# A change to a kernel

A Trainium2 kernel in Tile for eight cores. Each change is traced through the code before it is run; then its result is given, and at the end why.

## The inputs

From the reference program:

~~~python
D_MODEL = 2048
BATCH = 1
SEQ = 256
DEPTH = 1
N_HEADS = 8
HEAD_DIM = 128
N_KV_HEADS = 2
ATTN_WIDTH = N_HEADS * HEAD_DIM
KV_WIDTH = N_KV_HEADS * HEAD_DIM
IDX_HEADS = 16
IDX_DIM = 64
TOPK_MAX = 256
Q_BLOCK = 128
N_BUCKETS = 32
MAX_DISTANCE = 128
POOL_WINDOWS = (2, 4, 8, 16)
N_POOL_GROUPS = 4
POOL_WIDTH = 1024
POOL_GROUP = POOL_WIDTH // N_POOL_GROUPS
PEER_HEADS = 8
PEER_KEYS = 128
PEER_QDIM = 256
PEER_TOPK = 16
N_EXPERTS = PEER_KEYS * PEER_KEYS
PEER_CHUNK = 128
EPS = 1e-6
NEG = -1e30
SPLITS = (ATTN_WIDTH, KV_WIDTH, KV_WIDTH, IDX_HEADS * IDX_DIM, IDX_DIM, IDX_HEADS, POOL_WIDTH, D_MODEL, D_MODEL)
IN_WIDTH = sum(SPLITS)
kernel_name = 'hybrid_dsa_pool_peer_block'
_drawn_inputs = setup_float32
def setup_float32(seed: int = 0) -> dict:
    key = jax.random.key(0)
    ks = jax.random.split(key, 20)
    f32 = jnp.float32
    nrm = lambda k, shape, s: jax.random.normal(k, shape, f32) * s
    return {
        'x': nrm(ks[0], (BATCH, SEQ, D_MODEL), 1.0),
        'c': nrm(ks[1], (BATCH, D_MODEL), 1.0),
        'w_ada': nrm(ks[2], (DEPTH, D_MODEL, 6 * D_MODEL), 0.5 * D_MODEL ** -0.5),
        'b_ada': nrm(ks[3], (DEPTH, 6 * D_MODEL), 0.01),
        'g_norm1': 1.0 + nrm(ks[4], (DEPTH, D_MODEL), 0.05),
        'g_norm2': 1.0 + nrm(ks[5], (DEPTH, D_MODEL), 0.05),
        'w_in': nrm(ks[6], (DEPTH, D_MODEL, IN_WIDTH), D_MODEL ** -0.5),
        'g_q': 1.0 + nrm(ks[7], (DEPTH, HEAD_DIM), 0.05),
        'g_k': 1.0 + nrm(ks[8], (DEPTH, HEAD_DIM), 0.05),
        'rel_bias': nrm(ks[9], (N_BUCKETS, N_HEADS), 0.5),
        'pool_w': nrm(ks[10], (DEPTH, N_POOL_GROUPS, POOL_GROUP, POOL_GROUP), POOL_GROUP ** -0.5),
        'pool_scale': 1.0 + nrm(ks[11], (DEPTH, POOL_WIDTH), 0.05),
        'w_attn_br': nrm(ks[12], (DEPTH, ATTN_WIDTH, D_MODEL), ATTN_WIDTH ** -0.5),
        'w_pool_br': nrm(ks[13], (DEPTH, POOL_WIDTH, D_MODEL), POOL_WIDTH ** -0.5),
        'w_out': nrm(ks[14], (DEPTH, D_MODEL, D_MODEL), D_MODEL ** -0.5),
        'w_peer_q': nrm(ks[15], (DEPTH, D_MODEL, PEER_HEADS * PEER_QDIM), D_MODEL ** -0.5),
        'peer_keys': nrm(ks[16], (DEPTH, PEER_HEADS, 2, PEER_KEYS, PEER_QDIM // 2), (PEER_QDIM // 2) ** -0.5),
        'peer_u': nrm(ks[17], (DEPTH, N_EXPERTS, D_MODEL), D_MODEL ** -0.5),
        'peer_v': nrm(ks[18], (DEPTH, N_EXPERTS, D_MODEL), PEER_HEADS ** -0.5),
    }
def setup_float32(seed=0):
    import zlib
    import numpy as np
    out = dict(_drawn_inputs(seed))
    spreads = {}
    factors = {'b_ada': 5.24,
     'g_norm1': 4.403,
     'g_norm2': 15.885,
     'g_q': 8.0,
     'g_k': 8.0,
     'rel_bias': 3.022,
     'pool_scale': 6.214}
    for name, (base, spread) in spreads.items():
        noise = np.random.default_rng([zlib.crc32(name.encode()), seed]).standard_normal(out[name].shape)
        drawn = base * np.exp(spread * noise) if base else spread * noise
        out[name] = __import__('jax').numpy.asarray(drawn.astype(out[name].dtype))
    for name, factor in factors.items():
        out[name] = (out[name] * factor).astype(out[name].dtype)
    return out
def setup_inputs():
    return {k: jnp.asarray(v).astype(jnp.bfloat16) for k, v in setup_float32(0).items()}
~~~

## The kernel

This version passes the check below. Parts that the changes do not touch are left out, as marked.

~~~python
import math
import ml_dtypes
import numpy as np
import concourse.bass as bass
from concourse import mybir
F32 = mybir.dt.float32
BF16 = mybir.dt.bfloat16
U32 = mybir.dt.uint32
ALU = mybir.AluOpType
ACTF = mybir.ActivationFunctionType
AX = mybir.AxisListType
GROUPS = [list(range(8))]
EPS = 1e-6
ZP = 272
DEPTH = 4
def input_shard_spec():
    c = ("core_a", "core_b", "hbm")
    return {
        "w_attn_br": (None, None, c),
        "w_pool_br": (None, None, c),
        "w_out": (None, None, c),
        "w_peer_q": (None, None, c),
# ... lines 23 to 29 left out
def _bucket(dist):
    n = np.maximum(dist, 0)
    nf = np.maximum(n, 1).astype(np.float32)
    large = 16 + (np.log(nf / np.float32(16)) / math.log(8) * 16).astype(np.int32)
    return np.where(n < 16, n, np.minimum(large, 31))
# ... lines 35 to 53 left out
def kernel(tc, ins, outs):
# ... lines 55 to 63 left out
    toep_d = nc.dram_tensor("toep_scratch", [1, 512], BF16)
    pid = nc.sync.partition_id()
    vpid = nc.vector.partition_id()
    apid = nc.scalar.partition_id()
    from contextlib import ExitStack, nullcontext
    with ExitStack() as es:
        P = es.enter_context(tc.tile_pool(name="persist", bufs=1))
        W = es.enter_context(tc.tile_pool(name="work", bufs=2))
        PS = es.enter_context(tc.tile_pool(name="ps", bufs=3, space=bass.MemoryType.PSUM))
        FI = es.enter_context(tc.tile_pool(name="fi", bufs=2, space=bass.MemoryType.PSUM))
        TU = es.enter_context(tc.tile_pool(name="tu", bufs=2, space=bass.MemoryType.PSUM))
        TR = es.enter_context(tc.tile_pool(name="tr", bufs=1, space=bass.MemoryType.PSUM))
        def mmt():
            return PS.tile([128, 512], F32, name="mm", tag="mm")
        def fit():
            return FI.tile([128, 512], F32, name="fi", tag="fi")
        def p(name, shape, dt=F32):
            return P.tile(shape, dt, name=name)
        def f256(name, shape=(128, 256)):
            return W.tile(list(shape), F32, name=name, tag="f256", bufs=7)
        def g256(name, shape=(128, 256)):
            return W.tile(list(shape), F32, name=name, tag="g256", bufs=3)
        R = es.enter_context(tc.tile_pool(name="overlay", bufs=1))
        sizes = {F32: 4, BF16: 2, U32: 4}
        mid = [92672]
        def ov(off, name, shape, dt=F32, bufs=1):
            return R.tile(shape, dt, name=name, offset=off, bufs=bufs)
        def md(name, shape, dt=F32):
            n = int(np.prod(shape[1:])) * sizes[dt]
            t = ov(mid[0], name, shape, dt)
            mid[0] += -(-n // 32) * 32
            assert mid[0] <= 119296, mid[0]
            return t
        def after(d, op):
            tc.add_manual_dep(
                d.ins, op.ins.name,
                mybir.DependencyInfo(mybir.DependencyClass.Sync, mybir.DependencyReason.DATA),
                reason="behind an exchange",
            )
        bulkq = []
        def bulk(out, in_):
            with tc.issue_after(bulkq[-1].ins) if bulkq else nullcontext():
                d = nc.sync.dma_start(out=out, in_=in_)
            if len(bulkq) >= DEPTH:
                tc.add_manual_dep(
                    d.ins, bulkq[-DEPTH].ins.name,
                    mybir.DependencyInfo(mybir.DependencyClass.Sync, mybir.DependencyReason.DATA),
                    reason="bounded load queue",
                )
            bulkq.append(d)
        def bulk_j(dst, src, n=4):
            m = dst.shape[1] // n
            for i in range(n):
                bulk(dst[:, i * m : i * m + m, :], src[:, i * m : i * m + m, :])
        m1_all = p("m1_all", [128, 8, 4])
        EB = 143872
# ... lines 120 to 129 left out
        ) as cc:
            sems = iter(cc.sems)
            def bcast(dst, src, **kw):
                s = next(sems)
                n0 = len(nc.cur_bb.bb.instructions)
                inc = cc.remote_dma_broadcast_einops(dst, src, remote_sem=s, **kw)
                trig = nc.cur_bb.bb.instructions[-1]
                assert len(nc.cur_bb.bb.instructions) > n0
                cc.wait_inc(s, inc, acquire=[dst])
                return trig
            c_sb = p("c_sb", [128, 16], BF16)
            nc.sync.dma_start(out=c_sb[:], in_=ins["c"][0].rearrange("(p j) -> p j", j=16))
            x_nat = ov(68096, "x_nat", [128, 2, 2048], BF16)
            for t in range(2):
# ... lines 144 to 151 left out
            ones = p("ones", [128, 128])
            nc.vector.memset(ones[:], 1.0)
            epsc = p("epsc", [128, 1])
            nc.vector.memset(epsc[:], EPS)
            ioti = W.tile([128, 128], mybir.dt.int32, name="ioti", tag="sw")
            nc.gpsimd.iota(ioti[:], pattern=[[1, 128]], base=0, channel_multiplier=0)
            iot8 = p("iot8", [128, 128, 8], BF16)
            nc.gpsimd.tensor_copy(iot8[:], ioti[:].unsqueeze(2).to_broadcast([128, 128, 8]))
            wada = ins["w_ada"][0].rearrange("(p j) c -> p j c", j=16)
            def load_ada(m, t):
                bulk_j(t, wada[:, :, bass.ds(pid * 256 + 2048 * m, 256)])
                return t
            def ada_buf(i):
                return ov(76288 + 8192 * (i % 2), f"ada{i}", [128, 16, 256], BF16)
            oh = p("oh", [32, 512], BF16)
            nc.gpsimd.dma_start(out=oh[:], in_=onehot_d[:, :])
            relb = p("relb", [32, 1], BF16)
            with nc.allow_non_contiguous_dma(reason="one column"):
                nc.gpsimd.dma_start(out=relb[:], in_=ins["rel_bias"][:, :])
            prow = p("prow", [128, 128], BF16)
            nc.vector.memset(prow[:], 0.0)
            bada = ins["b_ada"][0].rearrange("(m c) -> m c", m=6)
            for h in range(2):
                nc.sync.dma_start(out=prow[h * 6 : h * 6 + 6, :], in_=bada[:, bass.ds(pid * 256 + 128 * h, 128)])
            nc.gpsimd.dma_start(out=prow[12:28, :], in_=ins["g_norm1"][0].rearrange("(j p) -> j p", p=128))
            nc.gpsimd.dma_start(out=prow[30:31, :], in_=ins["pool_scale"][:, :])
            nc.gpsimd.dma_start(out=prow[31:32, :], in_=ins["g_q"][:, :])
            nc.gpsimd.dma_start(out=prow[32:33, :], in_=ins["g_k"][:, :])
            nc.sync.dma_start(
                out=prow[28:30, :], in_=ins["g_norm2"][0].rearrange("(j p) -> j p", p=128)[bass.ds(pid * 2, 2), :]
            )
            adas = {0: load_ada(0, ada_buf(0)), 1: load_ada(1, ada_buf(1))}
            win = ins["w_in"][0].rearrange("(j p) c -> p j c", p=128)
            wi = ov(16384, "wi", [128, 16, 208], BF16)
            bulk(wi[:, :, 128:208], win[:, :, 2560:2640])
            bulk_j(wi[:, :, 0:128], win[:, :, bass.ds(pid * 128 + 1536, 128)])
            n_m1 = len(bulkq) - 2
            pair = p("pair", [128, 2])
            nc.sync.dma_start(out=pair[64:80, :], in_=pair_d[bass.ds(pid, 1), :, :].rearrange("o p c -> (o p) c"))
            wq = ov(23040, "wq", [128, 16, 256], BF16)
            wv = ov(31232, "wv", [128, 16, 256], BF16)
            bulk_j(wq[:, :, 128:256], win[:, :, bass.ds((pid // 4) * 128 + 1024, 128)])
            bulk_j(wv[:, :, 0:128], win[:, :, bass.ds((pid // 4) * 128 + 1280, 128)])
            bulk_j(wq[:, :, 0:128], win[:, :, bass.ds(pid * 128, 128)])
            bulk_j(wv[:, :, 128:256], win[:, :, bass.ds(pid * 128 + 2640, 128)])
            with tc.issue_after(bulkq[-1].ins):
                pw = p("pw", [128, 2, 128], BF16)
                nc.sync.dma_start(out=pw[:], in_=ins["pool_w"][0, 0].rearrange("(t p) e -> p t e", p=128))
                cau = p("cau", [64, 128])
                for hf in range(2):
                    for t in range(2):
                        nc.sync.dma_start(
                            out=cau[hf * 32 + t * 16 : hf * 32 + t * 16 + 16, :],
                            in_=causal_d[bass.ds(pid * 16 + 128 * t, 16), hf * 128 : hf * 128 + 128],
                        )
                sel = p("sel", [128, 2, 96])
                nc.sync.dma_start(out=sel[:], in_=sel_d[:, :].rearrange("p (t q) -> p t q", t=2))
                band = md("band", [128, 2, 256])
                nc.sync.dma_start(out=band[:], in_=band_d[bass.ds(pid, 1), :, :].rearrange("o (t p) c -> p (o t) c", p=128))
            uview = ins["peer_u"][0].rearrange("(b p) d -> p b d", p=128)
            uns = {}
            def load_u(b):
                uns[b] = W.tile([128, 2048], BF16, name="un", tag="un", bufs=4)
                for i in range(2):
                    bulk(uns[b][:, i * 1024 : i * 1024 + 1024], uview[:, b, i * 1024 : i * 1024 + 1024])
            wg = ov(43520, "wg", [128, 16, 512], BF16)
            bulk_j(wg[:, :, 0:256], win[:, :, bass.ds(pid * 256 + 3664, 256)])
            bulk_j(wg[:, :, 256:512], win[:, :, bass.ds(pid * 256 + 5712, 256)])
            wab = ov(119296, "wab", [128, 8, 256], BF16)
            wpb = ov(123392, "wpb", [128, 8, 256], BF16)
            wo = ov(127488, "wo", [128, 16, 256], BF16)
            wpq = ov(135680, "wpq", [128, 16, 256], BF16)
            bulk_j(wpb, ins["w_pool_br"][0].rearrange("(k p) c -> p k c", p=128), 2)
            bulk_j(wab, ins["w_attn_br"][0].rearrange("(k p) c -> p k c", p=128), 2)
            bulk_j(wo, ins["w_out"][0].rearrange("(k p) c -> p k c", p=128))
            n_mk = len(bulkq) - 4
            adas[2] = load_ada(2, ada_buf(2))
            adas[4] = load_ada(4, ov(16384, "ada4", [128, 16, 256], BF16))
            adas[3] = load_ada(3, ov(24576, "ada3", [128, 16, 256], BF16))
            kn = p("kn", [128, 2, 128], BF16)
            bulk(kn, ins["peer_keys"][0, 0].rearrange("t n d -> n t d"))
            bulk_j(wpq, ins["w_peer_q"][0].rearrange("(k p) c -> p k c", p=128))
            for b in range(3):
                load_u(b)
            n_z = len(bulkq) - 6
            cf = p("cf", [128, 16])
            cf_act = nc.scalar.activation(cf[:], c_sb[:], ACTF.Silu)
            warm = p("warm", [128, 1])
            with tc.issue_after(cf_act.ins):
                nc.scalar.activation(warm[:], ones[:, 0:1], ACTF.Sqrt)
            cs = p("cs", [128, 16, 2], BF16)
            nc.vector.tensor_copy(cs[:, :, 0], cf[:])
            nc.vector.tensor_sub(cs[:, :, 1], cf[:], cs[:, :, 0])
            mod = p("mod", [128, 12])
            lastmm = [None]
            def ada_part(ms, ps):
                for m in ms:
                    for h in range(2):
                        o = (h * 6 + m) * 2
                        for j in range(16):
                            lastmm[0] = nc.tensor.matmul(
                                ps[:, o : o + 2], adas[m][:, j, h * 128 : h * 128 + 128], cs[:, j, :],
                                start=(j == 0), stop=(j == 15),
                            )
                lo, n = min(ms), len(ms)
                psv = ps[:, 0:24].rearrange("p (h m u) -> p h m u", h=2, m=6)[:, :, lo : lo + n, :]
                dst = mod[:].rearrange("p (h m) -> p h m", h=2)[:, :, lo : lo + n]
                bb = pt[:, 0:12].rearrange("p (h m) -> p h m", h=2)[:, :, lo : lo + n]
                tmp = W.tile([128, 2, n], F32, name="adat", tag="adat")
                nc.vector.tensor_tensor(tmp[:], bb, psv[:, :, :, 0], ALU.add)
                nc.vector.tensor_add(dst, tmp[:], psv[:, :, :, 1])
            junk = ov(59904, "junk", [128, 2048], BF16)
            ssx = p("ssx", [128, 3])
            junk2 = ov(64000, "junk2", [128, 2048], BF16)
            nc.scalar.activation(junk[:], x_nat[:, 0, :], ACTF.Square, accum_out=ssx[:, 0:1])
            nc.vector.tensor_tensor_reduce(
                junk2[:, 0:1024], x_nat[:, 1, 0:1024], x_nat[:, 1, 0:1024], 1.0, 0.0, ALU.mult, ALU.add,
                accum_out=ssx[:, 1:2],
            )
            nc.scalar.activation(junk2[:, 1024:2048], x_nat[:, 1, 1024:2048], ACTF.Square, accum_out=ssx[:, 2:3])
            nc.vector.tensor_add(ssx[:, 1:2], ssx[:, 1:2], ssx[:, 2:3])
            rst = p("rst", [128, 2])
            nc.vector.tensor_scalar(rst[:], ssx[:, 0:2], 1.0 / 2048, EPS, ALU.mult, ALU.add)
            nc.scalar.activation(rst[:], rst[:], ACTF.Sqrt)
            nc.vector.reciprocal(rst[:], rst[:])
            rbp = mmt()
            for t in range(2):
                dg = W.tile([128, 128], F32, name="dg", tag="dg")
# ... lines 280 to 283 left out
            pt_ps = TR.tile([128, 128], BF16, name="trp", tag="tr")
# ... lines 285 to 295 left out
            trow = W.tile([1, 512], BF16, name="trow", tag="eq", bufs=1)
# ... lines 297 to 299 left out
            def keep_warm(anchor, n):
                ps = fit()
                with tc.issue_after(anchor.ins):
                    for i in range(n):
                        nc.tensor.matmul(ps[:], identb[:], iot8[:, 0:64, :], start=True, stop=True)
# ... lines 305 to 320 left out
            for h in range(2):
                am = W.tile([128, 1], F32, name="am", tag="am")
                am_op = nc.vector.tensor_tensor(am[:], a1ps[h][:, 0:1], pt[:, h * 6 + 1 : h * 6 + 2], ALU.add)
                m1_copy = nc.vector.tensor_tensor(m1[:, 2 * h + 1 : 2 * h + 2], a1ps[h][:, 1:2], am[:], ALU.add)
            after(bulkq[n_m1], am_op)
            m1_trig = bcast(m1_all[:], m1[:], repeat="R p f -> S p R f")
            bias = md("bias", [128, 2, 256], BF16)
# ... lines 328 to 334 left out
            for j0 in range(0, 16, 4):
                tp = TU.tile([128, 4, 256], BF16, name="trx", tag="tu")
                with tc.issue_after(ada_last.ins if j0 > 8 else ada0_last.ins) if j0 >= 8 else nullcontext():
                    for j in range(4):
                        for t in range(2):
# ... lines 340 to 342 left out
                            )
                with tc.issue_after(m1_copy.ins) if j0 >= 8 else nullcontext():
                    nc.vector.tensor_tensor(
                        xh[:, j0 : j0 + 4, :], tp[:], rb[:].unsqueeze(1).to_broadcast([128, 4, 256]), ALU.mult
# ... lines 347 to 355 left out
            for j in range(16):
# ... lines 357 to 359 left out
                t32 = f256("t32")
                eng = nc.gpsimd if j % 2 else nc.vector
                t32_last = eng.tensor_scalar(t32[:], xh[:, j, :], a1[:, j : j + 1], sh1[:, j : j + 1], ALU.mult, ALU.add)
                nc.vector.tensor_sub(hl[:, j, :], t32[:], hh[:, j, :])
# ... lines 364 to 366 left out
            for i in range(16 + lag):
                for src, j in ((hh, i), (hl, i - lag)):
                    if 0 <= j < 16:
                        f, l = src is hh and j == 0, src is hl and j == 15
                        with tc.issue_after(prev.ins) if prev else nullcontext():
                            nc.tensor.matmul(ik_ps[0:80, 0:256], wi[:, j, 128:208], src[:, j, :], start=f, stop=l)
                            idx_last = nc.tensor.matmul(iq_ps[:, 0:256], wi[:, j, 0:128], src[:, j, :], start=f, stop=l)
# ... lines 374 to 380 left out
            iw_ps = TR.tile([128, 2, 2], F32, name="iwp", tag="tr")
# ... lines 382 to 401 left out
            def emit_u(b, anchor, split=True, act_after=None):
                ut_b = ov(4096 * b, f"uT{b}", [128, 16, 128], BF16)
                for half in range(2):
                    tp = TU.tile([128, 8, 128], BF16, name="tru", tag="tu")
                    with tc.issue_after(anchor.ins):
                        for k in range(8):
                            kk = half * 8 + k
                            last = nc.tensor.transpose(tp[:, k, :], uns[b][:, kk * 128 : kk * 128 + 128], identb[:])
                    dst = ut_b[:, half * 8 : half * 8 + 8, :]
                    if half and split:
                        nc.vector.tensor_copy(dst, tp[:])
                    else:
                        with tc.issue_after(act_after.ins) if act_after else nullcontext():
                            nc.scalar.copy(dst, tp[:])
                uT[b] = ut_b
                return last
            uT = {}
            def colmajor(wt, c0, srcs):
                ps = fit()
                n = len(srcs) * 16
                i = 0
                for j in range(16):
                    for src in srcs:
                        lastmm[0] = nc.tensor.matmul(
                            ps[:, 0:256], wt[:, j, c0 : c0 + 128], src[:, j, :], start=(i == 0), stop=(i == n - 1)
                        )
                        i += 1
                return ps
            rn_act = [None]
            norm_mm = [None]
            def head_norm(ps, n, i, name, nps, anchor=None, act_anchor=None):
                raw = md(f"{name}r", [128, n])
                gcol = p(f"gcol{i}", [128, 1])
                nc.vector.tensor_scalar_mul(gcol[:], pt[:, 31 + i : 32 + i], 1.0 if i else 128 ** -0.5)
                nc.scalar.activation(raw[:], ps[:, 0:n], ACTF.Copy, scale=gcol[:])
                sq = g256("sq")
                nc.scalar.activation(sq[:, 0:n], ps[:, 0:n], ACTF.Square)
                with tc.issue_after(anchor.ins) if anchor else nullcontext():
                    norm_mm[0] = nc.tensor.matmul(nps[:, 0:n], ones[:], sq[:, 0:n], start=True, stop=True)
                rn = g256("rn")
                with tc.issue_after(act_anchor.ins) if act_anchor else nullcontext():
                    rn_act[0] = nc.scalar.activation(
                        rn[:, 0:n], nps[:, 0:n], ACTF.Abs_reciprocal_sqrt, bias=epsc[:], scale=1.0 / 128
# ... lines 445 to 469 left out
            def select_matmuls(anchor):
                for i in range(4):
                    hf, t = i // 2, i % 2
                    with tc.issue_after(anchor.ins):
                        last = nc.tensor.matmul(
                            sc_ps[0:64, 0:128], sel[:, t, 32 - 32 * hf : 96 - 32 * hf],
                            sc_all[:, t, hf * 128 : hf * 128 + 128], start=(i == 0), stop=(i == 3),
                        )
                return last
            q_ps = fit()
            q_half = None
            for i in range(32):
                src, j = (hh, hl)[i % 2], i // 2
                with tc.issue_after((q_half or kv_last).ins) if i in (0, 16) else nullcontext():
                    q_last = nc.tensor.matmul(
                        q_ps[:, 0:256], wq[:, j, 0:128], src[:, j, :], start=(i == 0), stop=(i == 31)
# ... lines 486 to 492 left out
            def pool_part(t):
                ps = fit()
                for j in range(16):
                    last = nc.tensor.matmul(
                        ps[:, 0:128], hh[:, j, t * 128 : t * 128 + 128], wv[:, j, 128:256],
                        start=(j == 0), stop=(j == 15),
                    )
                plf_ps.append(ps)
                return last
            with tc.issue_after(q_last.ins):
# ... lines 503 to 515 left out
            tpx = TU.tile([128, 2, 256], BF16, name="trxo", tag="tu")
# ... lines 517 to 526 left out
            for i in range(8):
                nc.vector.max(m8[:, i, :], cur[:])
                if i < 7:
                    nxt = W.tile([64, 128], F32, name="scw", tag="f256", bufs=7)
                    mr_op = nc.vector.match_replace(nxt[:], m8[:, i, :], cur[:], -3.0e38)
                    cur = nxt
            after(bulkq[n_mk], mr_op)
            both = p("both", [32, 64])
            thr0 = p("thr0", [32, 1])
# ... lines 536 to 560 left out
            def gate(i, anchor, act_after=None):
                with tc.issue_after(anchor.ins):
                    ps = colmajor(wg, i * 128, (hh,))
                gate_last.append(lastmm[0])
                with tc.issue_after(act_after.ins) if act_after else nullcontext():
                    gate_act[0] = nc.scalar.activation(sg[:, i, :], ps[:, 0:256], ACTF.Tanh, scale=0.5)
            v_sb = md("v_sb", [128, 2, 128], BF16)
            tpv = TR.tile([128, 2, 128], BF16, name="trv", tag="tr")
# ... lines 569 to 582 left out
            for t in range(2):
                ps = lps[t]
                lg = f256("lg")
                mx = W.tile([128, 1], F32, name="mx", tag="mx")
# ... lines 587 to 593 left out
                sm = W.tile([128, 1], F32, name="sm", tag="sm")
                pe_act = nc.scalar.activation(pe[:], lg[:], ACTF.Exp, bias=mx[:], accum_out=sm[:])
                pes.append((pe, sm))
            gate(0, lg_last, pe_act)
            gate(1, gate_last[0], pe_act)
            pTs = md("pTs", [128, 2, 256], BF16)
            for t in range(2):
                pe, sm = pes[t]
                nc.vector.reciprocal(sm[:], sm[:])
                pb = W.tile([128, 256], BF16, name="pb", tag="pb")
                nc.vector.tensor_scalar_mul(pb[:], pe[:], sm[:])
                tp = TR.tile([128, 2, 128], BF16, name="trp2", tag="tr")
# ... lines 606 to 644 left out
        ) as cc:
# ... lines 646 to 648 left out
            for dh in range(2):
# ... lines 650 to 653 left out
                        ps[:, 0:256], wpb[:, k, dh * 128 : dh * 128 + 128], pl_all[:, k, :], start=(k == 0), stop=(k == 7)
                    )
                t1 = f256("t1m")
                nc.vector.scalar_tensor_tensor(t1[:], sg[:, 2 + dh, :], 1.0, ps[:, 0:256], ALU.add, ALU.mult)
                t1s.append(t1)
            for dh in range(2):
                ps = mmt()
                for k in range(8):
                    y_last = nc.tensor.matmul(
                        ps[:, 0:256], wab[:, k, dh * 128 : dh * 128 + 128], o_all[:, k, :], start=(k == 0), stop=(k == 7)
                    )
                t2 = f256("t2m")
                nc.vector.scalar_tensor_tensor(t2[:], sg[:, dh, :], 1.0, ps[:, 0:256], ALU.add, ALU.mult)
                mg_add = nc.vector.tensor_add(mg[:, dh, :], t2[:], t1s[dh][:])
                mg_trig = bcast(mg_all[:, dh], mg[:, dh, :], repeat="R p t -> S p R t")
            with tc.issue_after(y_last.ins):
                ada_part([2], fit())
                ada_part([4], fit())
            keep_warm(lastmm[0], 6)
            gth = p("gth", [128, 2])
            nc.vector.tensor_scalar_mul(gth[:], modv[:, :, 2], 0.5)
            x1 = ov(EB, "x1", [128, 2, 256])
            zh = ov(EB + 11264, "zh", [128, 2, ZP], BF16)
            sqs = []
            a2 = p("a2", [128, 2])
            nc.vector.scalar_tensor_tensor(a2[:], modv[:, :, 4], 1.0, pt[:, 28:30], ALU.add, ALU.mult)
            wps = [mmt(), mmt()]
            def wo_part(h, dh):
                for k in range(8):
                    last = nc.tensor.matmul(
                        wps[h][:, 0:256], wo[:, k * 2 + dh, h * 128 : h * 128 + 128], mg_all[:, dh, k, :],
                        start=(dh + k == 0), stop=(dh * 8 + k == 15),
                    )
                return last
            wo_last = wo_part(0, 0)
            with tc.issue_after(wo_last.ins):
                wo_last = wo_part(1, 0)
            with tc.issue_after(wo_last.ins):
                ada_part([3], fit())
            with tc.issue_after(mg_add.ins):
                nc.vector.memset(zh[:, :, 256:ZP], 0.0)
                nc.vector.tensor_copy(zh[:, :, 256], modv[:, :, 3])
            wo_last = lastmm[0]
            for h in range(2):
                with tc.issue_after(wo_last.ins):
                    wo_last = wo_part(h, 1)
                ps = wps[h]
                nc.vector.scalar_tensor_tensor(
                    x1[:, h, :], ps[:, 0:256], gth[:, h : h + 1], xo[:, h, :], ALU.mult, ALU.add
                )
                nc.scalar.activation(zh[:, h, 0:256], x1[:, h, :], ACTF.Copy, scale=a2[:, h : h + 1])
                bcast(zh_all[:, h], zh[:, h, :], repeat="R p t -> S p R t")
                sq = f256("sq2")
                sq_act = nc.scalar.activation(sq[:], x1[:, h, :], ACTF.Square)
                sqs.append(sq)
            ss_ps = mmt()
            for h in range(2):
                nc.tensor.matmul(ss_ps[0:1, 0:256], ones[:, 0:1], sqs[h][:], start=(h == 0), stop=(h == 1))
            ss_snd = ov(EB + 9728, "ss_snd", [1, 256])
            after(bulkq[n_z], sq_act)
            nc.vector.tensor_copy(ss_snd[:], ss_ps[0:1, 0:256])
            bcast(ss_all[:], ss_snd[:], repeat="R p t -> S (R p) t")
            pqT = ov(EB + 3072, "pqT", [128, 2, 256])
            with tc.issue_after(sq_act.ins):
                nc.scalar.activation(warm[:], epsc[:], ACTF.Abs_reciprocal_sqrt)
            kT = p("kT", [128, 2, 128])
            tpk = TU.tile([128, 2, 128], BF16, name="trk", tag="tu")
            with tc.issue_after(wo_last.ins):
                for i in range(2):
                    nc.tensor.transpose(tpk[:, i, :], kn[:, i, :], identb[:])
            with tc.issue_after(sq_act.ins):
                nc.scalar.copy(kT[:], tpk[:])
            x1_ps = fit()
            for t in range(2):
                for h in range(2):
                  with tc.issue_after(wo_last.ins):
                    nc.tensor.transpose(
                        x1_ps[:, t * 256 + h * 128 : t * 256 + h * 128 + 128], x1[:, h, t * 128 : t * 128 + 128], ident
                    )
            x1t = ov(EB + 5120, "x1t", [128, 2, 256])
            nc.scalar.copy(x1t[:], x1_ps[:].rearrange("p (t c) -> p t c", t=2))
            pps = [mmt(), mmt()]
            def pq_part(h, i):
                for r in range(8):
                    last = nc.tensor.matmul(
                        pps[i][:, 0:257], wpq[:, r * 2 + h, i * 128 : i * 128 + 128], zh_all[:, h, r, 0:257],
                        start=(h + r == 0), stop=(h * 8 + r == 15),
                    )
                return last
            pq_part(0, 0)
            pq_part(0, 1)
            pq_last = pq_part(1, 0)
            r2_ps = fit()
            r2_mm = nc.tensor.matmul(r2_ps[:, 0:256], ones[0:8, :], ss_all[:], start=True, stop=True)
            r2 = ov(EB + 8704, "r2", [128, 256])
            nc.scalar.activation(r2[:], r2_ps[:, 0:256], ACTF.Abs_reciprocal_sqrt, bias=epsc[:], scale=1.0 / 2048)
            with tc.issue_after(r2_mm.ins):
                pq_last = pq_part(1, 1)
            for i in range(2):
                ps = pps[i]
                nc.vector.tensor_tensor(pqT[:, i, :], ps[:, 0:256], r2[:], ALU.mult)
                bc = W.tile([128, 1], F32, name="bc", tag="bc")
                nc.vector.tensor_copy(bc[:], ps[:, 256:257])
                nc.vector.tensor_scalar_add(pqT[:, i, :], pqT[:, i, :], bc[:])
            ls_snd = ov(EB + 7168, "ls_snd", [16, 3, 256], BF16)
            for t in range(2):
                ps = mmt()
                for i in range(2):
                    nc.tensor.matmul(
                        ps[:, i * 128 : i * 128 + 128], pqT[:, i, t * 128 : t * 128 + 128], kT[:, i, :],
                        start=True, stop=True,
                    )
                sb = f256("sub", [128, 2, 128])
                nc.scalar.copy(sb[:], ps[:, 0:256].rearrange("p (i n) -> p i n", i=2))
                v16 = W.tile([128, 2, 16], F32, name="v16", tag="v16")
                i16 = W.tile([128, 2, 16], U32, name="i16", tag="i16")
                s2s = []
                for i in range(2):
                    nc.vector.max(v16[:, i, 0:8], sb[:, i, :])
                for i in range(2):
                    s2 = W.tile([128, 128], F32, name="sw", tag="sw")
                    nc.vector.match_replace(s2[:], v16[:, i, 0:8], sb[:, i, :], -3.0e38)
                    s2s.append(s2)
                for i in range(2):
                    nc.vector.max(v16[:, i, 8:16], s2s[i][:])
# ... lines 779 to 788 left out
                b16 = W.tile([128, 16], F32, name="b16", tag="b16")
                p16 = W.tile([128, 16], U32, name="p16", tag="p16")
# ... lines 791 to 796 left out
                ab = W.tile([128, 2, 16], U32, name="ab", tag="ab")
                nc.vector.tensor_scalar(ab[:, 0, :], p16[:], 4, None, ALU.logical_shift_right)
                nc.vector.tensor_scalar(ab[:, 1, :], p16[:], 15, None, ALU.bitwise_and)
                abf = W.tile([128, 2, 16], F32, name="abf", tag="abf")
                nc.vector.tensor_copy(abf[:], ab[:])
                i16f = W.tile([128, 2, 16], F32, name="i16f", tag="i16f")
                nc.vector.tensor_copy(i16f[:], i16[:])
                lst = W.tile([128, 3, 16], BF16, name="lst", tag="lst")
                eq = W.tile([128, 2, 16, 16], F32, name="eq", tag="eq", bufs=1)
                nc.vector.tensor_tensor(
                    eq[:], abf[:].unsqueeze(3).to_broadcast([128, 2, 16, 16]), iota16[:], ALU.is_equal
                )
                nc.vector.tensor_tensor(
                    eq[:], eq[:], i16f[:].unsqueeze(2).to_broadcast([128, 2, 16, 16]), ALU.mult
                )
                with nc.allow_low_precision(reason="whole numbers below 128"):
                    nc.vector.reduce_sum(lst[:, 0:2, :], eq[:], axis=AX.X)
                nb = W.tile([128, 1], F32, name="nb", tag="nb")
                nc.vector.tensor_scalar_mul(nb[:], b16[:, 0:1], -1.0)
                ge = W.tile([128, 16], F32, name="ge", tag="ge")
                gs = W.tile([128, 1], F32, name="gs", tag="gs")
                nc.scalar.activation(ge[:], b16[:], ACTF.Exp, bias=nb[:], accum_out=gs[:])
                nc.vector.reciprocal(gs[:], gs[:])
                nc.vector.tensor_scalar_mul(lst[:, 2, :], ge[:], gs[:])
                tp = TR.tile([16, 3, 128], BF16, name="trl", tag="tr")
                for i in range(3):
                    nc.tensor.transpose(tp[:, i, :], lst[:, i, :], identb[:])
                nc.vector.tensor_copy(ls_snd[:, :, t * 128 : t * 128 + 128], tp[:])
            bcast(ls_all[:], ls_snd[:], rearrange="R k l (S t) -> S (R k) l t")
        g_all = ov(119296, "g_all", [128, 8, 16, 32], BF16)
        pieces = ((0, 0, 256), (1, 0, 128), (1, 128, 64), (1, 192, 64))
        po_red = [
            ov((127488, 131584, 133632, 134656)[i], f"po_red{i}", [128, 8, n], BF16)
            for i, (h, t0, n) in enumerate(pieces)
        ]
        out_all = [
            ov((135680, 139776, 141824, 143872)[i], f"out_all{i}", [min(n, 128), -(-n // 128), 8, 128], BF16)
            for i, (h, t0, n) in enumerate(pieces)
        ]
        with tc.collective(
            replica_groups=GROUPS, sems=9, shared_outs=[g_all[:]] + [t[:] for t in po_red] + [t[:] for t in out_all]
        ) as cc:
            sems = iter(cc.sems)
            g_snd = ov(100864, "g_snd", [128, 8, 16, 32], BF16)
            for t0 in range(0, 32, 8):
                A1 = ov(109056, "A1", [128, 128, 8], BF16, bufs=2)
                A2 = ov(113152, "A2", [128, 128, 8], BF16, bufs=2)
                def lrow(l):
                    return ls_all[:, l, t0 : t0 + 8].unsqueeze(1).to_broadcast([128, 128, 8])
                nc.vector.tensor_tensor(A2[:], iot8[:], lrow(1), ALU.is_equal)
                nc.vector.tensor_tensor(A1[:], iot8[:], lrow(0), ALU.is_equal)
                nc.vector.tensor_tensor(A1[:], A1[:], lrow(2), ALU.mult)
                for u in range(2):
                    ps = fit()
                    for t in range(4):
                        nc.tensor.matmul(
                            ps[:, t * 128 : t * 128 + 128], A2[:, :, u * 4 + t], A1[:, :, u * 4 + t],
                            start=True, stop=True,
                        )
                    nc.scalar.copy(
                        g_snd[:].rearrange("p s i t -> p (s i) t")[:, :, t0 + u * 4 : t0 + u * 4 + 4],
                        ps[:].rearrange("p (t n) -> p n t", t=4),
                    )
            bcast(g_all[:], g_snd[:], rearrange="R p S i t -> S p R i t")
            aT = ov(92672, "aT", [128, 16, 256], BF16)
            vview = ins["peer_v"][0].rearrange("(b p) d -> p b d", p=128)
            vb = {}
            order = (12, 13, 0, 1, 2, 3, 4, 5, 6, 7, 8, 9, 10, 14, 15, 11)
            def load_v(b):
                off = 4096 * b if b < 12 else 74240 + 4096 * (b - 12)
                vb[b] = ov(off, f"v{b}", [128, 8, 2, 128], BF16)
                bulk(vb[b][:].rearrange("p r h c -> p (r h c)"), vview[:, b, :])
            for b in range(3, 7):
                load_u(b)
            for b in range(4):
                emit_u(b, pq_last, split=b < 3)
            uT_mm = []
            for b in range(16):
                if b >= 1 and b + 3 < 16:
                    emit_u(b + 3, uT_mm[-1], split=False)
                if 1 <= b <= 9:
                    load_u(b + 6)
                if b == 3:
                    adas[5] = load_ada(5, ov(82944, "ada5", [128, 16, 256], BF16))
                elif b > 3:
                    load_v(order[b - 4])
                if b == 8:
                    with tc.issue_after(uT_mm[-1].ins):
                        ada_part([5], fit())
                    uT_mm.append(lastmm[0])
                ps = mmt()
                with tc.issue_after(uT_mm[-1].ins) if uT_mm else nullcontext():
                    for h in range(2):
                        for r in range(8):
                            um = nc.tensor.matmul(
                                ps[:, 0:257], uT[b][:, r * 2 + h, :], zh_all[:, h, r, 0:257],
                                start=(h + r == 0), stop=(h * 8 + r == 15),
                            )
                uT_mm.append(um)
                ub = W.tile([128, 1], F32, name="ub", tag="ub")
                nc.vector.tensor_copy(ub[:], ps[:, 256:257])
                ut = g256("ut")
                nc.vector.tensor_tensor(ut[:], ps[:, 0:256], r2[:], ALU.mult)
                nc.scalar.activation(aT[:, b, :], ut[:], ACTF.Gelu, bias=ub[:])
            for k in range(12, 16):
                load_v(order[k])
            gt_ps = fit()
            for h in range(2):
                dg = W.tile([128, 128], F32, name="dg2", tag="dg")
                nc.vector.tensor_scalar_mul(dg[:], ident, modv[:, h, 5:6])
                nc.tensor.matmul(gt_ps[:, h * 128 : h * 128 + 128], ones[:], dg[:], start=True, stop=True)
            gtb = ov(118272, "gtb", [128, 256])
            nc.scalar.copy(gtb[:], gt_ps[:, 0:256])
            for b in order:
                nc.vector.tensor_mul(
                    aT[:, b, :].rearrange("p (r t) -> p r t", r=8), aT[:, b, :].rearrange("p (r t) -> p r t", r=8),
                    g_all[:, :, b, :],
                )
            last_piece = len(pieces) - 1
            def finish_piece(i, tree):
                h, t0, n = pieces[i]
                tok, nt = min(n, 128), -(-n // 128)
                o_fin = ov((117248, 117760, 118016, 108032)[i], f"o_fin{i}", [tok, nt, 128], BF16)
                for t in range(nt):
                    fps = FI.tile([tok, 128], F32, name="fin", tag="fi")
                    with tc.issue_after(vmm.ins):
                        if tree is not None:
                            last = nc.tensor.transpose(fps[:], tree[:, 0, t * 128 : t * 128 + tok], ident)
                        else:
                            for r in range(8):
                                last = nc.tensor.matmul(
                                    fps[:], po_red[i][:, r, :], identb[:], start=(r == 0), stop=(r == 7)
                                )
                    p0, tt = (t0 + t * 128) % 128, (t0 + t * 128) // 128
                    tmp = f256("fint", [128, 128])
                    nc.vector.tensor_tensor(tmp[0:tok, :], fps[:], gtb[0:tok, h * 128 : h * 128 + 128], ALU.mult)
                    nc.vector.tensor_add(
                        o_fin[:, t, :], tmp[0:tok, :], x1t[p0 : p0 + tok, tt, h * 128 : h * 128 + 128]
                    )
                bcast(out_all[i][:], o_fin[:], repeat="R p t c -> S p t R c")
                for t in range(nt):
                    lo = t0 + t * 128
                    nc.sync.dma_start(
                        out=out[0][lo : lo + tok, :].rearrange("p (r h c) -> p r h c", r=8, h=2)[:, :, h, :],
                        in_=out_all[i][:, t, :, :],
                    )
                return last
            trees = {}
            def sum_tree(i):
                n, tree = pieces[i][2], po_red[i]
                for m in (4, 2, 1):
                    nxt = ov(100864 + {4: 0, 2: 4096, 1: 6144}[m], f"sum{m}_{i}", [128, m, n])
                    nc.vector.tensor_tensor(nxt[:], tree[:, 0:m, :], tree[:, m : 2 * m, :], ALU.add)
                    tree = nxt
                trees[i] = tree
            due = {(2, 1): 0, (3, 1): 1, (3, 6): 2}
            anchor = None
            for i, (h, t0, n) in enumerate(pieces):
                snd = ov((109056, 113152, 115200, 116224)[i], f"po_snd{i}", [128, 8, n], BF16)
                for r in range(8):
                    if (i, r) in due:
                        anchor = finish_piece(due[i, r], trees[due[i, r]])
                        if due[i, r] + 1 < last_piece:
                            sum_tree(due[i, r] + 1)
                    ps = mmt()
                    with tc.issue_after(anchor.ins) if anchor else nullcontext():
                        for q, b in enumerate(order):
                            vmm = nc.tensor.matmul(
                                ps[:, 0:n], vb[b][:, r, h, :], aT[:, b, t0 : t0 + n], start=(q == 0), stop=(q == 15)
                            )
                    anchor = vmm
                    if r % 2 and (i == 0 or i == last_piece):
                        nc.vector.tensor_copy(snd[:, r, :], ps[:, 0:n])
                    else:
                        nc.scalar.copy(snd[:, r, :], ps[:, 0:n])
                bcast(po_red[i][:], snd[:], rearrange="R p S t -> S p R t")
                if i == 0:
                    sum_tree(0)
            finish_piece(last_piece, None)
~~~

## The check

Each version is built for the chip and then run in the instruction-level simulator with its race detector on. The run must end, and the outputs must be finite and agree with the reference within bounds. A version can fail by a data race, a semaphore race, a deadlock, NaN or inf, wrong values, a read of memory that it has not written, or a refusal by the build. The simulator fills memory that was never written with NaN and refuses most reads of bytes that still belong to an earlier tile. Tile gives a tile its slot at its first write; tiles of one tag take their slots in the order in which the code first writes them, while other ready work may be reordered; a deadlock over slots is found when the kernel is built.

## Change 1, to the kernel above

~~~diff
--- before.py
+++ after.py
@@ -211,7 +211,10 @@
             uview = ins["peer_u"][0].rearrange("(b p) d -> p b d", p=128)
             uns = {}
             def load_u(b):
-                uns[b] = W.tile([128, 2048], BF16, name="un", tag="un", bufs=4)
+                if b in (4, 5):
+                    uns[b] = ov(100864 + 4096 * (b - 4), f"un{b}", [128, 2048], BF16)
+                else:
+                    uns[b] = W.tile([128, 2048], BF16, name="un", tag="un", bufs=4)
                 for i in range(2):
                     bulk(uns[b][:, i * 1024 : i * 1024 + 1024], uview[:, b, i * 1024 : i * 1024 + 1024])
             wg = ov(43520, "wg", [128, 16, 512], BF16)
@@ -713,6 +716,8 @@
             after(bulkq[n_z], sq_act)
             nc.vector.tensor_copy(ss_snd[:], ss_ps[0:1, 0:256])
             bcast(ss_all[:], ss_snd[:], repeat="R p t -> S (R p) t")
+            for b in range(3, 6):
+                load_u(b)
             pqT = ov(EB + 3072, "pqT", [128, 2, 256])
             with tc.issue_after(sq_act.ins):
                 nc.scalar.activation(warm[:], epsc[:], ACTF.Abs_reciprocal_sqrt)
@@ -866,8 +871,7 @@
                 off = 4096 * b if b < 12 else 74240 + 4096 * (b - 12)
                 vb[b] = ov(off, f"v{b}", [128, 8, 2, 128], BF16)
                 bulk(vb[b][:].rearrange("p r h c -> p (r h c)"), vview[:, b, :])
-            for b in range(3, 7):
-                load_u(b)
+            load_u(6)
             for b in range(4):
                 emit_u(b, pq_last, split=b < 3)
             uT_mm = []
@@ -876,11 +880,11 @@
                     emit_u(b + 3, uT_mm[-1], split=False)
                 if 1 <= b <= 9:
                     load_u(b + 6)
-                if b == 3:
+                if b == 1:
                     adas[5] = load_ada(5, ov(82944, "ada5", [128, 16, 256], BF16))
-                elif b > 3:
+                if b > 3:
                     load_v(order[b - 4])
-                if b == 8:
+                if b == 5:
                     with tc.issue_after(uT_mm[-1].ins):
                         ada_part([5], fit())
                     uT_mm.append(lastmm[0])
@@ -936,12 +940,15 @@
                 bcast(out_all[i][:], o_fin[:], repeat="R p t c -> S p t R c")
                 for t in range(nt):
                     lo = t0 + t * 128
-                    nc.sync.dma_start(
+                    d = nc.sync.dma_start(
                         out=out[0][lo : lo + tok, :].rearrange("p (r h c) -> p r h c", r=8, h=2)[:, :, h, :],
                         in_=out_all[i][:, t, :, :],
                     )
+                    if i == 1:
+                        held.append(d)
                 return last
             trees = {}
+            held = []
             def sum_tree(i):
                 n, tree = pieces[i][2], po_red[i]
                 for m in (4, 2, 1):
@@ -949,7 +956,7 @@
                     nc.vector.tensor_tensor(nxt[:], tree[:, 0:m, :], tree[:, m : 2 * m, :], ALU.add)
                     tree = nxt
                 trees[i] = tree
-            due = {(2, 1): 0, (3, 1): 1, (3, 6): 2}
+            due = {(1, 6): 0, (3, 0): 1, (3, 7): 2}
             anchor = None
             for i, (h, t0, n) in enumerate(pieces):
                 snd = ov((109056, 113152, 115200, 116224)[i], f"po_snd{i}", [128, 8, n], BF16)
@@ -966,10 +973,12 @@
                             )
                     anchor = vmm
                     if r % 2 and (i == 0 or i == last_piece):
-                        nc.vector.tensor_copy(snd[:, r, :], ps[:, 0:n])
+                        evac = nc.vector.tensor_copy(snd[:, r, :], ps[:, 0:n])
                     else:
                         nc.scalar.copy(snd[:, r, :], ps[:, 0:n])
                 bcast(po_red[i][:], snd[:], rearrange="R p S t -> S p R t")
                 if i == 0:
                     sum_tree(0)
+            for d in held:
+                after(d, evac)
             finish_piece(last_piece, None)
~~~

### Trace

1. The hunks in order.
- `load_u`: blocks 4 and 5 leave tag "un" (bufs=4) for overlay tiles at 100864 and 104960, 4096 bytes each.
- After `bcast(ss_all...)`: `load_u(3..5)` now comes in the second collective.
- Third collective: `load_u(6)` replaces `load_u(3..6)`.
- Loop over b: the `ada5` load moves from b=3 to b=1, `elif b > 3` becomes `if b > 3`, and `ada_part([5], fit())` moves from b=8 to b=5.
- `finish_piece`: output DMAs of piece 1 are collected in `held`.
- `due`: (2,1):0, (3,1):1, (3,6):2 become (1,6):0, (3,0):1, (3,7):2.
- `evac` names the DVE copy, and `after(d, evac)` delays the held DMAs.

2. Overlay tiles: who shares their bytes? `un4` covers 100864 to 104960 and `un5` covers 104960 to 109056. `g_snd` is `ov(100864, ...)` with 8*16*32*2 = 8192 bytes, ending at 109056, so the overlap is exact. `aT` ends at 92672 + 8192 = 100864 and does not touch them. The `A1` tiles start at 109056.
In code order the loads come first, then the writes of `g_snd`, then the reads of `un4` (`emit_u(4, uT_mm[-1])` at b=1) and of `un5` (b=2). `g_snd` must therefore wait for those transposes.

3. Does that wait close a cycle? `emit_u(4)` needs the matmuls of b=0, and `emit_u(5)` those of b=1. They read `uT[0]`, `uT[1]` and `zh_all`, and write tag "mm". The transposes use tag "tu", evacuated by `nc.scalar.copy(dst, tp[:])` into offsets 16384 and 20480. None of this reads `g_all` or takes an "fi" slot.
The two "fi" slots are held by the first `g_snd` matmuls until the copies run. The next "fi" user after those eight is `ada_part([5], fit())` at b=5, later than both transposes. Work that is ready may pass the waiting copies, so there is no cycle. The printed code already has the pattern: `adas[4]` at 16384 is loaded in code ahead of the reads of `wi` at 16384.

4. Tag "un": the order is now 0, 1, 2, 3, 6, 7, 8, 9, 10 and so on. Block 6 takes the slot of 0, read by `emit_u(0)`. Block 7 (b=1) takes that of 1, 8 that of 2, and 9 that of 3. Block 10 (b=4) takes that of 6, read by `emit_u(6)` at b=3. Block 15 (b=9) takes that of 11, read at b=8. Every release precedes its load in code.
`n_z = len(bulkq) - 6` is computed before the moved loads and still names the first half of block 0. Some earlier occupants of 100864 to 109056 come from `md` calls on omitted lines; nothing is inferred from them.

5. `ada5`: 82944 to 91136. It overlaps `ada_buf(0)`, whose last tenant `adas[2]` is read by `ada_part([2], fit())` in the second collective, and `ada_buf(1)`. It also overlaps v14 (82432 to 86528) and v15 (86528 to 90624), which are `order[13]` and `order[14]`, loaded after the loop. Its reads at b=5 follow its load at b=1, and `modv[:, h, 5:6]` is read only after the loop. At b=3 neither branch loads a v block, as before. This closes.

6. `due` with real indices. `pieces` has four entries, so `last_piece` is 3. For i=0 no key matches. After r=7, `bcast(po_red[0]...)` and `sum_tree(0)` run, so `trees[0]` exists. For i=1 and r=0 to 5 nothing is due.
At (1,6), `finish_piece(0, trees[0])` runs, and its data has been received. Then `if due[i, r] + 1 < last_piece:` gives 1 < 3, so `sum_tree(1)` is called there.

7. What does `sum_tree(1)` read at (1,6)? It starts with `tree = po_red[1]` and issues `nc.vector.tensor_tensor(nxt[:], tree[:, 0:m, :], tree[:, m : 2 * m, :], ALU.add)` with m=4: rows 0 to 3 plus rows 4 to 7 of a [128, 8, 128] tile at 131584. The only writer of that tile is `bcast(po_red[i][:], snd[:], ...)` with i=1, which stands after the r loop of i=1. Its `cc.wait_inc(s, inc, acquire=[dst])` comes after the add too.
When the add is traced, `snd[:, 6, :]` and `snd[:, 7, :]` of piece 1 have not yet been computed on this core. Under the old table `sum_tree(1)` stood at (2,1), behind that broadcast.

8. Could something later hold the add back until the data arrives? Dependencies are taken from accesses traced so far, and the broadcast comes later in code. It can wait for the add, but the add cannot wait for it. `trees[1]` is not rebuilt afterwards either: at (3,0) `finish_piece(1, trees[1])` takes the early sum.
The bytes at 131584 to 133632 last held part of `wo` (127488 to 135680), so the add meets an earlier tile's bytes in a tile not yet filled. Peers' writes to `po_red[1]` are not ordered with this read either, but they follow each peer's own r=7 work, so the unfilled read ranks first.

9. The other `due` entries. At (3,0), `sum_tree(2)` reads `po_red[2]`, broadcast after the loop of i=2. At (3,7), piece 2 is finished with `trees[2]` set, and 3 < 3 is false. Both close.

10. `held`: it is defined before any call appends to it. `finish_piece(1)` appends one DMA (nt = 1). `evac` ends as the copy of (3,7), since 7 % 2 is 1 and i is `last_piece`. That copy depends on matmuls anchored behind `finish_piece(2)`, which never reads the output written by the held DMA. No cycle appears.

11. Weighing: the overlay sharing and the early `ada5` close through slot waits and loop order. The add in `sum_tree(1)` at (1,6) precedes this core's own broadcast of `po_red[1]` and its acquire on every schedule. The forecast is a refused read of an unfilled tile; a race with the peers' writes, a refusal at build and wrong values are the lesser candidates.

Verdict before the run: it reads memory that it has not written, or goes out of bounds (chance of passing: 3 in 100).

### Result

The version read memory that it had not written, or went out of bounds.

~~~text
concourse.bass_interp.WorkerFailure: Worker process crashed during simulation: 1 (exit code 1), 2 (exit code 1), 3 (exit code 1), 4 (exit code 1), 6 (exit code 1), 7 (exit code 1), 8 (exit code 1)
Worker 1 raised RuntimeError: Attempt to read data for sbuf tensor po_red1_1358 (id: 208) accessed memory that's potentially conflicting with
- wo_222 (line 90, id: 39)
(The other workers' errors are in this exception's `raised`, and on stderr.)
~~~

## Trying a fix

Step 7 found this fault. At (1,6) the condition `due[i, r] + 1 < last_piece` starts `sum_tree(1)` ahead of the piece 1 broadcast, the only writer of `po_red[1]`; its tile at 131584 still carries bytes of `wo`, hence the conflict of `po_red1_1358` with `wo_222`. The sum must follow that broadcast.

~~~diff
--- before.py
+++ after.py
@@ -964,5 +964,5 @@
                     if (i, r) in due:
                         anchor = finish_piece(due[i, r], trees[due[i, r]])
-                        if due[i, r] + 1 < last_piece:
+                        if due[i, r] + 1 < i:
                             sum_tree(due[i, r] + 1)
                     ps = mmt()
@@ -978,6 +978,6 @@
                         nc.scalar.copy(snd[:, r, :], ps[:, 0:n])
                 bcast(po_red[i][:], snd[:], rearrange="R p S t -> S p R t")
-                if i == 0:
-                    sum_tree(0)
+                if i < 2:
+                    sum_tree(i)
             for d in held:
                 after(d, evac)
~~~

At (1,6) the condition is 1 < 1, so no sum starts; `sum_tree(1)` now follows its broadcast and waits for the received rows. At (3,0), 2 < 3 still builds tree 2 after the reads of tree 1 on the same bytes; at (3,7), 3 < 3 is false. `finish_piece(0)` reads tree 0 before tree 1 overwrites it. No slot, byte or semaphore count changes. The held DMAs and late output remain unproved by a run, a modest risk. Chance of passing: 89 in 100.

The patched version passed the check.

The run confirms that the patch cures the fault: piece 1 is summed behind its own broadcast. It was not run on a chip. The patch adds no order beyond the data's and gives up no part of the change, since piece 0 is still finished at (1, 6). Moving that entry to (2, 0) would also mend the order, but would give up this earlier finish. The two hunks were tested only together, so neither is proven alone.

## Why change 1 failed

A wait declared by `cc.wait_inc` binds later accesses of its `acquire` buffers, not earlier ones, so a sum that stands earlier in the code does not wait for its count. In the kernel before the change, the same guard was safe because (2, 1) comes after piece 1's broadcast. By the code a chip would be harmed too: nothing holds the add until the rows arrive, so it can sum old weight bytes, and `finish_piece(1, trees[1])` sends that sum to the output (not run on a chip).

The trace in hindsight. The forecast was right. Steps 6 to 8 decided it.

One sentence of step 4 is false: "Every release precedes its load in code" does not hold for block 6. `load_u(6)` stands ahead of the loop that calls `emit_u(0)`, whose transposes are the reads that free its slot. That is harmless: the load waits for the slot, the kernel before the change also had `load_u(4)` to `load_u(6)` ahead of those reads, and the patched version keeps `load_u(6)` there.

Step 4 set aside the `md` tenants of 100864 to 109056, some of whose lines are left out. The patched version keeps the overlay loads, the early `ada5` and the held DMAs, so the doubts of steps 2 to 5 and 10 are settled for the simulator. The race with the peers' writes, named in step 8, is gone there, since the sum now follows the acquire.

To carry over. When a schedule table is moved, run every call that hangs on its entries, and check that each receive buffer read there has its broadcast and acquire earlier in the code.
